# Transformer encoder layer: latent and differential attention, then squared-ReLU feed-forward

A Trainium2 kernel in Tile, and a series of changes to it. Each change is traced through the code, then its result is given.

The kernel runs two kinds of attention for four heads, the output projection over 16 token tiles in `ORDER`, and a feed-forward block whose matrix products use seven block products each instead of eight. TensorE multiplies high and low halves of split operands into eight PSUM banks; ScalarE and VectorE evacuate and split, GpSimd forms block sums, and SP issues the DMAs. SBUF tiles share a fixed number of slots per tag, for instance 8 for `P`, 22 for `W` and 7 for `L`, while `x2D`, `hcD` and `uD` hold intermediates in DRAM. Deferred work sits as generators in `behind_products`; `tick` advances the first one and `drain` empties the list or runs it through a named entry. Semaphores follow from the recorded order of reads and writes, and `ordered`, `behind` and `set_fence` add order on an engine.

## The inputs

The reference program's inputs, by name, type and shape:

~~~text
x: float32 [1, 2048, 1024]
attn_norm_w: float32 [1, 1024]
w_in: float32 [1, 1024, 1984]
q_a_norm_w: float32 [1, 256]
w_uq: float32 [1, 256, 768]
kv_a_norm_w: float32 [1, 128]
w_ukv: float32 [1, 128, 1024]
mla_q_norm_w: float32 [1, 192]
mla_k_norm_w: float32 [1, 192]
diff_q_norm_w: float32 [1, 64]
diff_k_norm_w: float32 [1, 64]
lambda_q1: float32 [1, 64]
lambda_k1: float32 [1, 64]
lambda_q2: float32 [1, 64]
lambda_k2: float32 [1, 64]
diff_out_norm_w: float32 [1, 128]
w_out: float32 [1, 1024, 1024]
mlp_norm_w: float32 [1, 1024]
w_up: float32 [1, 1024, 4096]
w_down: float32 [1, 4096, 1024]
rel_bias: float32 [32, 4]
~~~

## The kernel

This version passes the check below. Parts that the changes do not touch are left out, as marked.

~~~python
import math
import re
from contextlib import ExitStack
import numpy as np
import concourse.bass as bass
import concourse.tile as tile
from concourse import mybir
from concourse._compat import with_exitstack
F32 = mybir.dt.float32
F32R = mybir.dt.float32r
F16 = mybir.dt.float16
BF16 = mybir.dt.bfloat16
AF = mybir.ActivationFunctionType
ALU = mybir.AluOpType
AX = mybir.AxisListType.X
P = 128
S = 2048
D = 1024
NT = S // P
KD = D // P
CQ, CKV, RP = 256, 128, 64
GA = CQ + CKV + RP
IN_W = GA + 3 * 512
H = 4
FF = 4096
NFF = FF // P
EPS = 1e-6
LAM_INIT = 0.8 - 0.6 * math.exp(0.0)
SB, OB = 7, 1
QS = 2.0 ** 11
PS_ = 2.0 ** 12
VS = 2.0 ** 13
NPAIR = NFF // 2
GP = 2
PAIRS = {1: (0, 0), 2: (1, 1), 3: (6, 2), 4: (2, 6), 5: (3, 3), 6: (4, 4), 7: (5, 5)}
TOK = re.compile(r"([a-zA-Z]+?)(\d+)(['\"]?)(\d*)")
def _f(ap):
    return ap.bitcast(F32)
@with_exitstack
def encoder_layer(ctx: ExitStack, tc: tile.TileContext, a, out, stop=None):
    nc = tc.nc
    pool = ctx.enter_context(tc.tile_pool(name="sb", bufs=1))
    work = ctx.enter_context(tc.tile_pool(name="wk", bufs=1))
    psum = ctx.enter_context(tc.tile_pool(name="ps", bufs=1, space=bass.MemoryType.PSUM))
    drp = ctx.enter_context(tc.tile_pool(name="dr", bufs=1, space=bass.MemoryType.DRAM))
    const_pad = 48
    uid = [0]
    def nm(s):
        uid[0] += 1
        return f"{s}_{uid[0]}"
    BUFS = {"L": 7, "W": 22, "P": 8, "X4": 3, "N2": 6}
    def sb(tag, shape, dt=F32):
        return work.tile(shape, dt, tag=tag, name=nm(tag), bufs=BUFS[tag])
    def const(name, shape, dt=F32):
        return pool.tile(shape, dt, tag=name, name=name, bufs=1)
    def small(tag, shape, bufs=2, dt=F32):
        return pool.tile(shape, dt, tag=tag, name=nm(tag), bufs=bufs)
    turn = [0]
    def ps():
        turn[0] += 1
        return pso() if turn[0] % 8 == 0 else ps1()
    def ps1():
        return psum.tile([P, 512], F32, tag="D", name=nm("D"), bufs=SB)
    def pso():
        return psum.tile([P, 512], F32, tag="O", name=nm("O"), bufs=OB)
    def dram(name, shape, dt=F32):
        return drp.tile(shape, dt, tag=name, name=name)
    NOSYNC = mybir.DependencyInfo(mybir.DependencyClass.NoSync, mybir.DependencyReason.DATA)
    last = {}
    def ordered(ins):
        e = ins.ins.engine
        if e in last:
            tc.add_manual_dep(ins.ins, last[e].name, NOSYNC, reason="order")
        last[e] = ins.ins
    fence = {}
    def behind(*ins):
        for i in ins:
            f = fence.get(i.ins.engine)
            if f is not None:
                tc.add_manual_dep(i.ins, f.name, NOSYNC, reason="order")
    def set_fence(*ins):
        for i in ins:
            fence[i.ins.engine] = i.ins
    chain = [True]
    def dma(o, i):
        ins = nc.sync.dma_start(o, i)
        if chain[0]:
            ordered(ins)
    act = nc.scalar.activation
    mm = nc.tensor.matmul
    V = nc.vector
    G = nc.gpsimd
    def split(h, l, src, scale=None):
        hv = _f(h) if h.dtype == F32R else h
        if scale is None:
            return act(h, src, AF.Copy), V.tensor_tensor(l, src, hv, ALU.subtract)
        return act(h, src, AF.Copy, scale=scale), V.scalar_tensor_tensor(l, src, scale, hv, ALU.mult, ALU.subtract)
    def mm3(o, ah, al, bh, bl, first, last, more=False):
        return [
            mm(o, ah, bh, start=first, stop=False, skip_group_check=more),
            mm(o, ah, bl, start=False, stop=False, skip_group_check=more),
            mm(o, al, bh, start=False, stop=last, skip_group_check=more),
        ]
    def gscale(o, i, sc):
        return G.tensor_scalar(o, i, sc, 0.0, ALU.mult, ALU.add)
    root = []
    def rsqrt(o, d, tag, n):
        t = small(tag + "t", [P, n])
        u = small(tag + "u", [P, n])
        V.reciprocal(t, d)
        root.append(act(o, t, AF.Sqrt))
        V.tensor_tensor(u, o, o, ALU.mult)
        V.tensor_tensor(u, u, d, ALU.mult)
        V.tensor_scalar(u, u, -0.5, 1.5, ALU.mult, ALU.add)
        V.tensor_tensor(o, o, u, ALU.mult)
        return t
# ... lines 117 to 120 left out
    W_AT, W_QA, W_KV, W_ML, W_DO = 0, 8, 10, 11, 19
    def vec_setup():
        dma(wvec[:, W_QA : W_QA + 2], a["q_a_norm_w"].rearrange("o (k p) -> p (o k)", p=P))
        dma(wvec[:, W_KV : W_KV + 1], a["kv_a_norm_w"].rearrange("o (k p) -> p (o k)", p=P))
        dma(wvec[:, W_ML : W_ML + 8], a["mlp_norm_w"].rearrange("o (k p) -> p (o k)", p=P))
        dma(wvec[:, W_DO : W_DO + 1], a["diff_out_norm_w"].rearrange("o (k p) -> p (o k)", p=P))
# ... lines 127 to 135 left out
    NORMS = (("mla_q_norm_w", "mla_k_norm_w"), ("diff_q_norm_w", "diff_k_norm_w"))
    wr = []
    def attn_loads():
        wr.append(sb("N2", [P, 2, 256]))
        for j, (q, k) in enumerate(NORMS):
            n = (192, 64)[j]
            o = (0, 192)[j]
# ... lines 143 to 145 left out
    def attn_setup():
        V.tensor_scalar(wf, wvec[:, W_DO : W_DO + 1], 1.0 - LAM_INIT, None, ALU.mult)
        w = wr.pop()
        behind(V.tensor_tensor(w[:, 0, :], w[:, 0, :], w[:, 1, :], ALU.mult))
        mx = small("mx", [P, 8], 1)
        V.tensor_reduce(mx[:, 0:1], w[:, 0, 0:192], AX, ALU.max, apply_absolute_value=True)
        V.tensor_reduce(mx[:, 1:2], w[:, 0, 192:256], AX, ALU.max, apply_absolute_value=True)
        behind(V.tensor_reduce(mx[:, 2:3], rb_b, AX, ALU.max, apply_absolute_value=True))
        V.tensor_scalar(mx[:, 0:1], mx[:, 0:1], 192 ** -0.5, 1e-30, ALU.mult, ALU.max)
        V.tensor_scalar(mx[:, 2:3], mx[:, 2:3], 1.0 / 16, 1e-30, ALU.mult, ALU.max)
        V.scalar_tensor_tensor(mx[:, 1:2], mx[:, 1:2], 64 ** -0.5, mx[:, 2:3], ALU.mult, ALU.max)
        V.tensor_scalar(sig, mx[:, 0:2], QS ** -2, None, ALU.mult)
        V.reciprocal(mx[:, 4:6], mx[:, 0:2])
        V.tensor_scalar(mx[:, 4:6], mx[:, 4:6], QS, None, ALU.mult)
        V.tensor_scalar(wrow[:, 0:192], w[:, 0, 0:192], 192 ** -0.5, mx[:, 4:5], ALU.mult, ALU.mult)
        V.tensor_scalar(wrow[:, 192:256], w[:, 0, 192:256], 64 ** -0.5, mx[:, 5:6], ALU.mult, ALU.mult)
        V.tensor_copy(ebs, mx[:, 5:6])
    def lambda_setup():
        lamv = sb("N2", [P, 4, 64])
        for j, n in enumerate(("lambda_q1", "lambda_k1", "lambda_q2", "lambda_k2")):
            dma(lamv[:, j, :], a[n].rearrange("o d -> (o d)").partition_broadcast(P))
        lamp = sb("N2", [P, 2, 64])
        for j in range(2):
            V.tensor_tensor(lamp[:, j, :], lamv[:, 2 * j, :], lamv[:, 2 * j + 1, :], ALU.mult)
        lams = small("lams", [P, 4], 1)
        V.tensor_reduce(lams[:, 0:2], lamp, AX, ALU.add)
        act(lams[:, 2:4], lams[:, 0:2], AF.Exp)
        V.tensor_tensor(neglam, lams[:, 3:4], lams[:, 2:3], ALU.subtract)
        V.tensor_scalar(neglam, neglam, -LAM_INIT, None, ALU.add)
        V.tensor_scalar(lams[:, 0:1], neglam, -1.0, None, ALU.mult)
        V.tensor_tensor(lams[:, 0:1], lams[:, 0:1], neglam, ALU.max)
        V.tensor_scalar(lams[:, 0:1], lams[:, 0:1], 1.0, None, ALU.max)
        V.tensor_scalar(lams[:, 0:1], lams[:, 0:1], float(S), 1.0, ALU.mult, ALU.add)
        act(lng, lams[:, 0:1], AF.Ln)
        V.tensor_scalar(lng, lng, -1.0, 15 * math.log(2.0), ALU.mult, ALU.add)
    qA = dram("qA", [S, H, 4, P], F16)
    kA = dram("kA", [S, H, 2, P], F16)
    kR = dram("kR", [S, H, P], F16)
    qB = dram("qB", [S, H, 4, P], F16)
    kB = dram("kB", [S, H, 4, P], F16)
    vD = [dram(f"vD{i}", [S, 512]) for i in range(2)]
    bandD = dram("bandD", [H, P * 512])
    oD = [dram(f"oD{i}", [P, 2 * H, P]) for i in range(NT)]
    x2D = [dram(f"x2D{i}", [P, D]) for i in range(NT)]
    hcD = [dram(f"hcD{i}", [P, 7, 2, 512], F16) for i in range(4)]
    uD = [dram(f"uD{g}", [8, P, GP, 7, 2, P], F16) for g in range(NPAIR // GP)]
    x_ap = a["x"].rearrange("b (t p) d -> (b t) p d", p=P)
    def bias_setup():
        rb = small("rb", [P, H], 1)
        G.memset(rb, 0.0)
        dma(rb[0:32, :], a["rel_bias"])
        V.tensor_scalar(rb, rb, ebs, None, ALU.mult)
        oh = sb("N2", [P, 512])
        G.memset(oh, 0.0)
        dma(oh[0:32, :], a["c_onehot"])
        yield
        rbb = sb("N2", [P, H, P])
        V.tensor_copy(rbb, rb.unsqueeze(2).to_broadcast([P, H, P]))
        for h in range(H):
            pt = ps()
            mm(pt, rbb[:, h, :], oh, start=True, stop=True)
            st = sb("N2", [P, 512])
            act(st, pt, AF.Copy, scale=QS)
            dma(bandD[h].rearrange("(p j) -> p j", j=512), st)
        yield
        fv = small("farv", [64, 8], 1)
        V.tensor_scalar(fv[:, 0:4], rb_b[0:64, 15 * H : 16 * H], ebs[0:64], None, ALU.mult)
        V.tensor_scalar(fv[:, 4:8], rb_b[0:64, 31 * H : 32 * H], ebs[0:64], None, ALU.mult)
        fh = small("farh", [64, 8], 1, F16)
        fhf = small("farg", [64, 8], 1)
        fl = small("farl", [64, 8], 1)
        V.tensor_copy(fh, fv)
        V.tensor_copy(fhf, fh)
        V.tensor_tensor(fl, fv, fhf, ALU.subtract)
        tmp = sb("N2", [64, 4, 64])
        msk = tmp[:, 0].rearrange("p (j t) -> p j t", j=4)
        dma(msk, a["c_farmask"])
        e = tmp[:, 1].rearrange("p (h t) -> p h t", h=H)
        w = tmp[:, 3].rearrange("p (h t) -> p h t", h=H)
        for j in range(4):
            v = (fhf, fl)[j % 2][:, 4 * (j // 2) : 4 * (j // 2) + 4]
            o = w if j else e
            G.tensor_tensor(
                o, msk[:, j, :].unsqueeze(1).to_broadcast([64, H, NT]), v.unsqueeze(2).to_broadcast([64, H, NT]), ALU.mult
            )
            if j:
                G.tensor_tensor(e, e, w, ALU.add)
        pt = ps()
        nc.tensor.transpose(pt[0:64, 0:64], tmp[:, 1], ident[0:64, 0:64])
        et = small("faret", [64, 64], 1, F16)
        V.tensor_copy(et, pt[0:64, 0:64])
        kf = tmp[0:NT, 2]
        dma(kf, a["c_far"])
        kh = small("farkh", [NT, 64], 1, F16)
        V.tensor_scalar(kh, kf, QS, None, ALU.mult)
        yield
        for h in range(H):
            for m in range(2):
                for o, src in ((qB, et[NT * h : NT * h + NT]), (kB, kh)):
                    o = o[:, h, 2 * m + 1, 64:P].rearrange("(t p) c -> t p c", p=P)
                    behind(nc.sync.dma_start(o, src.unsqueeze(1).to_broadcast([NT, P, 64])))
                yield
# ... lines 248 to 257 left out
    def split_w(ws, w0):
        for k, (wh, wl, raw) in enumerate(ws):
            split(wh, wl, raw, wvec[:, w0 + k : w0 + k + 1])
    wU = []
    def load_wu():
        for src, n in ((a["w_uq"][0, 0:P, :], 768), (a["w_uq"][0, P : 2 * P, :], 768), (a["w_ukv"][0], D)):
            raw = sb("P", [P, n])
            dma(raw, src)
            wU.append((sb("W", [P, n], F32R), sb("W", [P, n], F32R), raw))
    wB, rawB = {}, {}
    def load_wB(g, q):
        raw = rawB[g, q] = sb("P" if 4 * g + q < 10 else "X4", [P, 2, 512])
        c0 = GA + 512 * g
        dma(raw, w_in[:, 2 * q : 2 * q + 2, c0 : c0 + 512])
# ... lines 272 to 315 left out
    def junk(n):
        return sb("N2", [P, n], BF16)
# ... lines 318 to 413 left out
    def weigh(v, c0, c1):
        w = wrow[:, c0:c1].unsqueeze(1).to_broadcast([P, v.shape[1], c1 - c0])
        G.tensor_tensor(v, v, w, ALU.mult)
    def flat(v):
        return v.rearrange("p a b c -> p (a b c)")
# ... lines 419 to 477 left out
    TAIL = S - 3 * P
# ... lines 479 to 489 left out
    def turn_in(o, src):
        return nc.sync.dma_start_transpose(o, src)
    def load_band(h):
        b = kv[1, h]["band"] = sb("N2", [P, 384])
        dma(b, bandD[h][127 : 127 + 128 * 511].rearrange("(p j) -> p j", j=511)[:, 0:384])
    def load_cols(tiles, c0, c1):
        for t, src in tiles:
            turn_in(t[:, c0:c1].unsqueeze(1), src[c0:c1])
    def raw_v(d, h, q, tag):
        src = vD[d][:, h * P : (h + 1) * P].rearrange("(k p) d -> p k d", p=P)
        raw = sb(tag, [P, 8, P])
        behind(nc.sync.dma_start(raw, src[:, 8 * q : 8 * q + 8, :]))
        return raw
    def split_v(d, h, sl, raw):
        v = sb("W", [P, 8, 2, P], F16)
        split(v[:, :, 0, :], v[:, :, 1, :], raw, vsc[:, 4 * d + h : 4 * d + h + 1])
        sl.setdefault("v", []).append(v)
    def load_q(d, h, g):
        c = slice(512 * g, 512 * g + 512)
        q = sb("X4", [P, 4, 512], F16)
        behind(turn_in(q, (qA, qB)[d][c, h].rearrange("t j c -> t (j c)")))
        return q
    def tile_of(t):
        return (t - 1) % NT
# ... lines 514 to 524 left out
    def split_group(g):
        for q in range(4 if (g, 0) not in wB else 0):
            split_wB(g, q)
    def lower(t):
        if t < NT:
            fr[t] = sweepA_front(xs.pop(t), xT[t])
# ... lines 531 to 606 left out
        def __init__(self, passes, sg, lns, qt, band, sm):
            self.passes, self.sg, self.lns, self.qt, self.band, self.sm = passes, sg, lns, qt, band, sm
            self.nmx = small("nmx", [P, 8], 4)
            self.n = 0
            self.ch = []
            self.p = []
        def scores(self, c):
            s = ps1()
            kc = slice(512 * c, 512 * c + 512)
            for j, (st, mv) in enumerate(self.passes):
                ordered(mm(s, st, mv[:, kc], start=j == 0, stop=j == len(self.passes) - 1))
            self.ch.append(s)
# ... lines 619 to 632 left out
        def shift(self):
            self.nm = small("nm1", [P, 1], 4)
            ordered(V.tensor_reduce(self.nm, self.nmx[:, 0 : self.n], AX, ALU.max, negate=True))
            ordered(V.tensor_scalar(self.nm, self.nm, self.sg, self.lns, ALU.mult, ALU.add))
        def exp(self, c):
            if c % 2 == 0:
                self.p.append(sb("P", [P, 1024]))
            o = self.p[-1][:, 512 * (c % 2) : 512 * (c % 2) + 512]
            last_exp[:] = [act(o, self.ch[c], AF.Exp, bias=self.nm, scale=self.sg, accum_out=self.sm[:, c : c + 1])]
            ordered(last_exp[0])
# ... lines 643 to 672 left out
        def rows(self, d):
            r = self.r[d]
            ordered(G.tensor_tensor(r[:, 0:1], r[:, 0:1], vin[:, H * d + self.h : H * d + self.h + 1], ALU.mult))
        def diff(self, hf):
            p1, p2 = self.soft[1].p[hf], self.soft[2].p[hf]
            ordered(V.scalar_tensor_tensor(p1, p2, self.cc, p1, ALU.mult, ALU.add))
# ... lines 679 to 686 left out
        def lo(self, d, hf):
            c = slice(1024 * hf, 1024 * hf + 1024)
            hl = self.hl[d]
            ordered(G.tensor_tensor(hl[:, 1, c], self.soft[d].p[hf], hl[:, 0, c], ALU.subtract))
        def transpose(self, d):
            self.pT[d] = sb("L", [P, 2 * NT, P], F16)
            set_fence(nc.sync.dma_start_transpose(self.pT[d], self.hl[d].rearrange("p i k -> p (i k)")))
# ... lines 694 to 704 left out
        def store(self, d):
            ob = sb("N2", [P, P])
            ordered(act(ob, self.o[d][:, 0:P], AF.Copy, scale=self.r[d][:, 0:1]))
            dma(oD[self.qt][:, 4 * d + self.h, :], ob)
    PROG = """
# ... lines 710 to 741 left out
    OS = 2.0 ** 9
    def raw_wo(k):
        raw = sb("W", [P, D])
        behind(nc.sync.dma_start(raw, a["w_out"][0, k * P : (k + 1) * P, :]))
        return raw
    def spread(x):
        b = sb("N2", [P, P])
        V.tensor_copy(b, x.to_broadcast([P, P]))
        return b
    def across(o, b, floor=1e-30, pt=None):
        pt = ps1() if pt is None else pt
        ordered(mm(pt[:, 0:P], b, ident, start=True, stop=True))
        V.tensor_reduce(o, pt[:, 0:P], AX, ALU.max)
        V.tensor_scalar(o, o, floor, None, ALU.max)
    def wo_stat(k, raw):
        behind(V.tensor_reduce(wmx[:, k : k + 1], raw, AX, ALU.max, apply_absolute_value=True))
    wob = []
    def wo_front():
        behind(V.tensor_copy(fac[:, 0:H], vin[:, 0:H]))
        V.tensor_scalar(fac[:, H:KD], wf.to_broadcast([P, H]), 1.0 / OS, None, ALU.mult)
        V.tensor_tensor(womx, wmx, fac, ALU.mult)
        V.tensor_reduce(wot[:, 0:1], womx, AX, ALU.max, apply_absolute_value=True)
        wob.append(spread(wot[:, 0:1]))
    def wo_scale():
        across(wot[:, 0:1], wob.pop())
        V.reciprocal(wot[:, 1:2], wot[:, 0:1])
        V.tensor_scalar(wsc, fac, wot[:, 1:2], 2.0 ** 14, ALU.mult, ALU.mult)
        V.tensor_scalar(kin, wot[:, 0:1], 2.0 ** -14, None, ALU.mult)
    def split_wo(k, raw):
        w = sb("W", [P, 2, D], F16)
        behind(*split(w[:, 0], w[:, 1], raw, wsc[:, k : k + 1]))
        wo.append((w[:, 0], w[:, 1]))
# ... lines 774 to 801 left out
    def ml_setup():
        w = wvec[:, W_ML : W_ML + KD]
        V.tensor_reduce(mlx[:, 1:2], w, AX, ALU.max, apply_absolute_value=True)
        across(mlx[:, 0:1], spread(mlx[:, 1:2]))
        V.reciprocal(mlx[:, 1:2], mlx[:, 0:1])
        V.tensor_scalar(w, w, mlx[:, 1:2], 2.0 ** 8, ALU.mult, ALU.mult)
# ... lines 808 to 817 left out
    def out_scale(ot, st):
        V.tensor_scalar(st, st, 1.0 / P, EPS, ALU.mult, ALU.add)
        rs = small("rsO", [P, 4])
        rsqrt(rs, st, "nO", 4)
        behind(root[-1])
        V.tensor_scalar(rs, rs, OS, None, ALU.mult)
        for h in range(H):
            gscale(ot[:, H + h, :], ot[:, H + h, :], rs[:, h : h + 1])
        return ot
    def out_front(ot, first=False):
        mix = sb("W", [P, 2, KD, P], F16)
        mh, ml = mix[:, 0], mix[:, 1]
        for hf in range(2):
            pt = ps()
            for k in range(4):
                ordered(nc.tensor.transpose(pt[:, k * P : (k + 1) * P], ot[:, 4 * hf + k, :], ident))
            h, l = mh[:, 4 * hf : 4 * hf + 4], ml[:, 4 * hf : 4 * hf + 4]
            v = pt.rearrange("p (k c) -> p k c", k=4)
            if first and hf == 0:
                V.tensor_copy(h, v)
                V.tensor_tensor(l, v, h, ALU.subtract)
            else:
                split(h, l, v)
            yield mh, ml
    def out_mid(t, j, mh, ml, hfs=(0, 1)):
        if j == 0 and hfs[0] == 0:
            acc[t] = sb("P", [P, D])
            behind(nc.sync.dma_start(acc[t], x_ap[t]))
        if hfs[0] == 0:
            sums[j] = ps()
        po = sums[j]
        c = slice(512 * j, 512 * j + 512)
        for k in range(4 * hfs[0], 4 * hfs[-1] + 4):
            for i in mm3(po, mh[:, k, :], ml[:, k, :], wo[k][0][:, c], wo[k][1][:, c], k == 0, k == KD - 1):
                ordered(i)
        if hfs[-1]:
            V.scalar_tensor_tensor(acc[t][:, c], po, kin, acc[t][:, c], ALU.mult, ALU.add)
    sums = {}
    ys = {}
    def out_norm(t):
        x2 = acc.pop(t)
        dma(x2D[t], x2)
        act(sb("N2", [P, D], BF16), x2, AF.Square, accum_out=ssq[:, t : t + 1])
        v = small("msX", [P, 1])
        V.tensor_scalar(v, ssq[:, t : t + 1], 1.0 / D, EPS, ALU.mult, ALU.add)
        rs = small("rsX", [P, 1])
        rsqrt(rs, v, "nX", 1)
        ys[t] = x2
        V.tensor_scalar(x2, x2, rs, None, ALU.mult)
    stage = {}
    behind_products, last_step = [], 4 * NPAIR // 2 - 1
    def tick(n):
        for _ in range(n):
            while behind_products:
                try:
                    next(behind_products[0])
                    break
                except StopIteration:
                    behind_products.pop(0)
    def drain(upto=None):
        while behind_products and (upto is None or upto in behind_products):
            tick(1)
    def combine_rows(b1, b2, put):
        b11, b21, b12, b22 = b1[:, 0], b1[:, 1], b2[:, 0], b2[:, 1]
        s = sb("P", [P, 2, 512])
        t1, t2 = s[:, 0], s[:, 1]
        G.tensor_tensor(t1, b12, b11, ALU.subtract)
        put(0, b11)
        yield
        G.tensor_tensor(t2, b22, t1, ALU.subtract)
        put(1, b21)
        yield
        G.tensor_tensor(b12, b22, b12, ALU.subtract)
        put(2, b22)
        yield
        G.tensor_tensor(b21, b21, t2, ALU.subtract)
        put(3, t1)
        yield
        put(4, t2)
        yield
        put(5, b12)
        yield
        put(6, b21)
    def out_back(t):
        y = ys.pop(t)
        if t == 0:
            for i in range(7):
                b = sb("L", [P, 2, 4, 512], F16)
                hT[0, i] = b[:, 0], b[:, 1]
        st = stage[t] = sb("P", [P, 2, 512])
        for hf in range(2):
            pt = ps()
            for k in range(4):
                c = 4 * hf + k
                ordered(nc.tensor.transpose(pt[:, k * P : (k + 1) * P], y[:, c * P : (c + 1) * P], ident))
            for k in range(4):
                c = W_ML + 4 * hf + k
                act(st[:, hf, k * P : k * P + P], pt[:, k * P : k * P + P], AF.Copy, scale=wvec[:, c : c + 1])
        if t < 8:
            return
        tq = t % 4
        def put(i, x):
            if t < 12:
                split(hT[0, i][0][:, tq], hT[0, i][1][:, tq], x)
            else:
                o = sb("N2", [P, 2, 512], F16)
                split(o[:, 0], o[:, 1], x)
                dma(hcD[tq][:, i].rearrange("p l c -> p (l c)"), o.rearrange("p l c -> p (l c)"))
        behind_products.append(combine_rows(stage.pop(t - 8), stage.pop(t), put))
    ORDER = [t for i in range(8) for t in (i, i + 8)]
    def out_proj():
        order = ORDER
        ot = {0: out_scale(*loaded)}
        last_wo = raww + [raw_wo(KD - 1)]
        front = out_front(ot.pop(0), True)
        mix = next(front)
        for j in range(2):
            out_mid(order[0], j, *mix, (0,))
        for k, raw in enumerate(last_wo):
            split_wo(KD - 2 + k, raw)
        yield
        next(front)
        ot[1] = out_scale(*out_load(order[1]))
        for i, t in enumerate(order):
            if i + 2 < NT:
                ot[i + 2] = out_scale(*out_load(order[i + 2]))
            hfs = (0, 1)[i == 0 :]
            out_mid(t, 0, *mix, hfs)
            tick(2)
            nxt = list(out_front(ot.pop(i + 1))) if i + 1 < NT else [None]
            if i >= 2:
                out_back(order[i - 2])
            tick(1)
            out_mid(t, 1, *mix, hfs)
            mix = nxt[-1]
            if i == 1:
                ml_setup()
            out_norm(t)
            tick(2)
            if i == 3:
                down_load(0, "W")
            if i == 4:
                behind_products.append(down_max(0))
            for p, j in enumerate((4, 7, 13)):
                if i == j:
                    up_load(p, "W" if p < 2 else "X4")
                if i == j + 1:
                    behind_products.append(up_stat(p))
                if i == j + 3 and p < 2:
                    up_scale(p)
                    behind_products.append(up_weights(p))
            yield
        out_back(order[-2])
    SLOT = (0, 1, 5, 2, 3, 4, 6)
    raws, sqs, wup = {}, {}, {}
    rawd, dmx, dsc = {}, {}, {}
    def up_load(p, tag):
        raws[p] = [sb(tag, [P, 2, 512]) for _ in range(2)]
        for i, r in enumerate(raws[p]):
            f = 2 * p + i
            dma(r.rearrange("p h (k f) -> p (h k) f", f=P), w_up[:, :, f * P : (f + 1) * P])
    def up_stat(p):
        q = sqs[p] = sb("N2", [P, 2 * P], BF16)
        for i, r in enumerate(raws[p]):
            sq = sb("N2", [P, KD, P], BF16)
            act(sq, r.rearrange("p h (k f) -> p (h k) f", f=P), AF.Square)
            yield
            with nc.allow_low_precision("a bound"):
                V.tensor_reduce(q[:, i * P : i * P + P], sq.rearrange("p k f -> p f k"), AX, ALU.add)
    def up_scale(p, pt=None):
        pt = ps() if pt is None else pt
        ordered(mm(pt[:, 0 : 2 * P], onesb, sqs[p], start=True, stop=True))
        t = small("usc", [P, 4])
        V.tensor_reduce(t[:, 0:1], pt[:, 0 : 2 * P], AX, ALU.max)
        V.tensor_scalar(t[:, 0:1], t[:, 0:1], 1.02, 1e-12, ALU.mult, ALU.max)
        V.reciprocal(t[:, 1:2], t[:, 0:1])
        c = cwt[:, p : p + 1]
        act(c, t[:, 1:2], AF.Sqrt, scale=2.0 ** 26)
        V.reciprocal(t[:, 2:3], c)
        V.tensor_tensor(gpt[:, p : p + 1], t[:, 2:3], t[:, 2:3], ALU.mult)
    def up_weights(p):
        ra, rb_ = raws.pop(p)
        w = wup[p] = [sb("W", [P, 2, 2, 512], F16) for _ in range(4)]
        c = cwt[:, p : p + 1]
        w1b, w2b, w1a, w2a = rb_[:, 0], rb_[:, 1], ra[:, 0], ra[:, 1]
        s = sb("N2", [P, 512])
        G.tensor_tensor(s, w1b, w2b, ALU.add)
        split(w[0][:, :, 0], w[0][:, :, 1], ra, c)
        yield
        G.tensor_tensor(w1b, w1a, w1b, ALU.subtract)
        split(w[1][:, 0, 0], w[1][:, 0, 1], s, c)
        yield
        G.tensor_tensor(s, s, w1a, ALU.subtract)
        split(w[2][:, :, 0], w[2][:, :, 1], rb_, c)
        yield
        G.tensor_tensor(w2a, w2a, s, ALU.subtract)
        split(w[1][:, 1, 0], w[1][:, 1, 1], s, c)
        yield
        split(w[3][:, 0, 0], w[3][:, 0, 1], w2a, c)
    def down_load(g, tag):
        n = 2 if tag == "L" else 1
        ts = [sb(tag, [P, n, 2, 512]) for _ in range(2 * GP // n)]
        rawd[g] = [ts[i // n][:, i % n] for i in range(2 * GP)]
        for i, r in enumerate(rawd[g]):
            f = 2 * GP * g + i
            dma(r.rearrange("p h c -> p (h c)"), a["w_down"][0, f * P : (f + 1) * P, :])
    def down_max(g):
        m = dmx[g] = small("dmx", [P, 2 * GP])
        for i, r in enumerate(rawd[g]):
            V.tensor_reduce(m[:, i : i + 1], r.rearrange("p h c -> p (h c)"), AX, ALU.max, apply_absolute_value=True)
            yield
        if g == 0:
            rawd.pop(g)
    qnext = []
    VQ = (2, 6, 10, 15)
    prev = prev2 = None
    for h in range(H):
        ahead = loads(h + 1) if h + 1 < H else iter(())
        for qt in range(NT):
            n = NT * h + qt
            if qt % 4 == 0 and n:
                qs = qnext.pop(), load_q(1, h, qt // 4)
            fetch = [lambda: next(ahead, None), lambda: None]
            if qt % 4 == 2 and n + 2 < NT * H:
                fetch[1] = lambda: qnext.append(load_q(0, *divmod(n // 4 + 1, 4)))
            if h == H - 1:
                fetch[0] = lambda: wo_step(qt)
            if h == H - 1 and qt == NT - 1:
                loaded = out_load(ORDER[0])
            cur = Step(h, qt, list(qs), [kv[d, h] for d in range(2)])
            run(PROG, (cur, prev, prev2), fetch)
            prev2, prev = prev, cur
            if h == 0 and qt == 0:
                v_scales()
                for i in range(4):
# ... lines 1053 to 1058 left out
    for _ in range(2):
        run(PROG, (None, prev, prev2))
        prev2, prev = prev, None
        next(rest)
    for _ in rest:
        pass
    out_ap = out.rearrange("b (t p) d -> (b t) p d", p=P)
    def block(bank, lefts, rights, first):
        n = len(lefts)
        for k, ((ah, al), (bh, bl)) in enumerate(zip(lefts, rights)):
            for i in mm3(bank, ah, al, bh, bl, first and k == 0, k == n - 1, not first):
                ordered(i)
    US = 2.0 ** -19
    drain()
    bank = [ps() for _ in range(8)]
    def up_step(n, c, p, hook, per):
        X, Y, Z = bank[3 * (n % 2) : 3 * (n % 2) + 3]
        w = wup[p]
        def prod(bank, n, first):
            ia, ib = PAIRS[n]
            s, i = divmod(SLOT[ia], 2)
            bh, bl = hT[c, ib]
            block(
                bank,
                [(w[s][:, i, 0, k * P : k * P + P], w[s][:, i, 1, k * P : k * P + P]) for k in range(4)],
                [(bh[:, :, k * P : k * P + P], bl[:, :, k * P : k * P + P]) for k in range(4)],
                first,
            )
        ca, cb = sb("X4", [P, 2, 512]), sb("P", [P, 2, 512])
        u11, u21, u12, u22 = ca[:, 0], ca[:, 1], cb[:, 0], cb[:, 1]
        def square(x):
            act(x, x, AF.Relu)
            act(x, x, AF.Square)
        prod(X, 1, True)
        act(u11, X, AF.Copy, scale=US)
        tick(per)
        prod(Z, 5, True)
        act(u22, Z, AF.Copy, scale=US)
        tick(per)
        prod(X, 6, False)
        act(u12, X, AF.Copy, scale=US)
        tick(per)
        prod(Y, 2, True)
        V.scalar_tensor_tensor(u11, Y, US, u11, ALU.mult, ALU.add)
        square(u11)
        tick(per)
        prod(X, 7, False)
        V.scalar_tensor_tensor(u22, X, US, u22, ALU.mult, ALU.add)
        square(u22)
        tick(per)
        hook()
        prod(Z, 3, False)
        V.scalar_tensor_tensor(u12, Z, US, u12, ALU.mult, ALU.add)
        V.scalar_tensor_tensor(u12, u12, 0.0, u12, ALU.max, ALU.mult)
        tick(per)
        prod(X, 4, False)
        act(u21, X, AF.Relu, scale=US)
        act(u21, u21, AF.Square)
        tick(per)
        behind_products.insert(len(behind_products) if n == last_step else 0, up_rest(c, p, ca, cb))
    def up_rest(c, p, ca, cb):
        u11, u21, u12, u22 = ca[:, 0], ca[:, 1], cb[:, 0], cb[:, 1]
        s = sb("P", [P, 2, 512])
        dst = uD[p // GP][4 * c : 4 * c + 4, :, p % GP].rearrange("t p i l c -> p t (i l c)")
        def put(i, x, n=2):
            o = sb("P" if n == 2 else "N2", [P, 4, n, 2, P], F16)
            h, l = (o[:, :, :, j].rearrange("p t i c -> p i t c") for j in range(2))
            v = x.rearrange("p i (t c) -> p i t c", t=4)
            act(h, v, AF.Copy)
            V.tensor_tensor(l, v, h, ALU.subtract)
            dma(dst[:, :, 2 * P * i : 2 * P * (i + n)], o.rearrange("p t i l c -> p t (i l c)"))
        G.tensor_tensor(s[:, 0], u12, u22, ALU.add)
        G.tensor_tensor(u12, u11, u12, ALU.subtract)
        G.tensor_tensor(s[:, 1], s[:, 0], u11, ALU.subtract)
        yield
        put(4, cb)
        yield
        put(2, s)
        yield
        put(0, ca)
        G.tensor_tensor(u21, u21, s[:, 1], ALU.subtract)
        yield
        put(6, ca[:, 1:2], 1)
    def down_front(g):
        m = dmx[g]
        for q in range(GP):
            V.tensor_scalar(m[:, 2 * q : 2 * q + 2], m[:, 2 * q : 2 * q + 2], gpt[:, GP * g + q : GP * g + q + 1], None, ALU.mult)
        t = small("dmt", [P, 1])
        V.tensor_reduce(t, m, AX, ALU.max)
        dsc[g] = spread(t)
    def down_scale(g):
        o = small("dsc", [P, GP + 3])
        across(o[:, GP : GP + 1], dsc[g], pt=bank[6 if g == 0 else 0])
        V.reciprocal(o[:, GP + 1 : GP + 2], o[:, GP : GP + 1])
        V.tensor_scalar(o[:, 0:GP], gpt[:, GP * g : GP * g + GP], o[:, GP + 1 : GP + 2], 2.0 ** 13, ALU.mult, ALU.mult)
        V.tensor_scalar(o[:, GP + 1 : GP + 2], o[:, GP : GP + 1], mlx[:, 0:1], 2.0 ** 9, ALU.mult, ALU.mult)
        V.tensor_scalar(o[:, GP + 2 : GP + 3], o[:, GP + 1 : GP + 2], mlx[:, 0:1], None, ALU.mult)
        dsc[g] = o
    wdn = {}
    def down_weights(g):
        t = [sb("L", [P, 2, GP, 2, 512], F16) for _ in range(3)] + [sb("W", [P, 1, GP, 2, 512], F16)]
        w = wdn[g] = [t[s // 2][:, s % 2] for s in SLOT]
        r = rawd.pop(g)
        sums = [sb("X4", [P, 2, 512]) for _ in range(GP)]
        def put(q, i, x):
            c = dsc[g][:, q : q + 1]
            split(w[i][:, q, 0], w[i][:, q, 1], x, c)
        for j in range(7):
            for q in range(GP):
                ra, rb_ = r[2 * q : 2 * q + 2]
                b11, b12, b21, b22 = ra[:, 0], ra[:, 1], rb_[:, 0], rb_[:, 1]
                t1, t2 = sums[q][:, 0], sums[q][:, 1]
                if j == 0:
                    G.tensor_tensor(t1, b12, b11, ALU.subtract)
                elif j == 1:
                    G.tensor_tensor(t2, b22, t1, ALU.subtract)
                elif j == 2:
                    G.tensor_tensor(b12, b22, b12, ALU.subtract)
                elif j == 4:
                    G.tensor_tensor(b21, b21, t2, ALU.subtract)
                put(q, *((0, b11), (3, t1), (4, t2), (1, b21), (5, b12), (2, b22), (6, b21))[j])
                yield
    us = {}
    def down_u(g, taus, tag="P"):
        for t in taus:
            if tag == "L":
                u = sb("L", [P, GP, 7, 2, P], F16)
                us[t] = [u[:, q] for q in range(GP)]
            else:
                us[t] = [sb(tag, [P, 7, 2, P], F16) for _ in range(GP)]
            for q, u in enumerate(us[t]):
                dma(u.rearrange("p i l c -> p (i l c)"), uD[g][t, :, q].rearrange("p i l c -> p (i l c)"))
    accs = {}
    def down_accs(taus):
        for t in taus:
            accs[t] = []
            for tt in (t, t + 8):
                x = sb("W", [P, D])
                dma(x, x2D[tt])
                accs[t] += [x[:, 0:512], x[:, 512:D]]
    TURN = ({"X": 0, "Z": 2, "Y": 4}, {"X": 6, "Z": 4, "Y": 2})
    def down_steps(g, n, taus, hook):
        part = {}
        bk = {(t, b): bank[TURN[n % 2][b] + i] for i, t in enumerate(taus) for b in "XYZ"}
        w, lam = wdn[g], dsc[g][:, GP + 2 : GP + 3]
        def prod(t, name, n, first):
            ia, ib = PAIRS[n]
            u, s = us[t], SLOT[ia]
            block(
                bk[t, name],
                [(u[q][:, s, 0], u[q][:, s, 1]) for q in range(GP)],
                [(w[ib][:, q, 0], w[ib][:, q, 1]) for q in range(GP)],
                first,
            )
        def keep(t, name, to):
            part[t, to] = x = sb("N2", [P, 512])
            act(x, bk[t, name], AF.Copy, scale=lam)
        def add(t, name, to):
            x = accs[t][to]
            V.scalar_tensor_tensor(x, bk[t, name], lam, x, ALU.mult, ALU.add)
            if (t, to) in part:
                G.tensor_tensor(x, x, part.pop((t, to)), ALU.add)
        for name, n, first, then, to in (
            ("X", 1, True, keep, 0),
            ("Z", 5, True, keep, 3),
            ("X", 6, False, keep, 1),
            ("Y", 2, True, add, 0),
            ("X", 7, False, add, 3),
            ("Z", 3, False, add, 1),
            ("X", 4, False, add, 2),
        ):
            if n == 4:
                hook()
            for t in taus:
                prod(t, name, n, first)
                then(t, name, to)
                tick(1)
    steps = [(p, c) for c in range(2) for p in range(4)]
    steps += [(p, c) for p in range(4, NPAIR - 2) for c in range(2)]
    steps += [(p, c) for c in range(2) for p in range(NPAIR - 2, NPAIR)]
    fresh = [p if i < 8 or (p, 0) == (p, c) else None for i, (p, c) in enumerate(steps)] + [None] * 3
    scaled, made = {0, 1}, {}
    last_step = len(steps) - 1
    for n, (p, c) in enumerate(steps):
        nxt, nxt2, nxt3 = fresh[n + 1 : n + 4]
        if n in made:
            drain(made[n])
        if n == 1:
            drain(made["tokens"])
            for i in range(7):
                b = hT[1, i] = [sb("W", [P, 4, 512], F16) for _ in range(2)]
                for l in range(2):
                    for tq in range(4):
                        dma(b[l][:, tq], hcD[tq][:, i, l])
        if n and nxt is not None:
            made[n + 1] = up_weights(nxt)
            behind_products.insert(0, made[n + 1])
        if n == 2:
            down_front(0)
        if n == last_step - 1:
            down_load(0, "L")
        if n == last_step:
            made["down"] = down_weights(0)
            behind_products.append(made["down"])
            down_u(0, (0, 1), "L")
        def hook():
            if n == 0:
                out_back(ORDER[-1])
                made["tokens"] = behind_products.pop()
                behind_products.insert(0, made["tokens"])
            if nxt3 is not None:
                up_load(nxt3, "P")
                if nxt3 not in sqs:
                    made[nxt3, "stat"] = up_stat(nxt3)
                    behind_products.append(made[nxt3, "stat"])
            if n == 3:
                down_scale(0)
        up_step(n, c, p, hook, 4 if n in (0, last_step) else 2)
        if nxt2 is not None and nxt2 not in scaled:
            if (nxt2, "stat") in made:
                drain(made[nxt2, "stat"])
            up_scale(nxt2, bank[6 + n % 2])
            scaled.add(nxt2)
        if (p, 0) not in steps[n + 1 :] and (p, 1) not in steps[n + 1 :] or n < 8:
            wup.pop(p)
    hT.clear()
    NG = NPAIR // GP
    TS = [(0, 1), (2, 3), (4, 5), (6, 7)]
    for g in range(NG):
        drain(made["down"])
        for i, taus in enumerate(TS):
            if g == 0:
                down_accs(taus)
            if i < 3 or g + 1 < NG:
                down_u(*((g, TS[i + 1]) if i < 3 else (g + 1, TS[0])))
            if g + 1 < NG:
                if i == 0:
                    down_load(g + 1, "W")
                if i == 2:
                    made["down"] = down_weights(g + 1)
                    behind_products.append(made["down"])
            def hook():
                if i == 1 and g + 1 < NG:
                    drain()
                    down_front(g + 1)
                    down_scale(g + 1)
            down_steps(g, i, taus, hook)
            if i == 0 and g + 1 < NG:
                behind_products.append(down_max(g + 1))
            if g == NG - 1:
                for t in taus:
                    for j, x in enumerate(accs[t]):
                        dma(out_ap[t + 8 * (j // 2)][:, 512 * (j % 2) : 512 * (j % 2) + 512], x)
        wdn.pop(g)
_INS = [
    "x", "attn_norm_w", "w_in", "q_a_norm_w", "w_uq", "kv_a_norm_w", "w_ukv", "mla_q_norm_w", "mla_k_norm_w",
    "diff_q_norm_w", "diff_k_norm_w", "lambda_q1", "lambda_k1", "lambda_q2", "lambda_k2", "diff_out_norm_w",
    "w_out", "mlp_norm_w", "w_up", "w_down", "rel_bias",
]
def _shape_constants():
# ... lines 1319 to 1348 left out
def kernel(**inputs):
# ... lines 1350 to 1357 left out
    for name, v in given.items():
        arrays[f"in_{name}_dram"] = v
        args[name] = nc.dram_tensor(f"in_{name}_dram", v.shape, _mybir.dt.from_np(v.dtype), kind="ExternalInput").ap()
    out = nc.dram_tensor("out_0_dram", (1, S, D), F32, kind="ExternalOutput").ap()
# ... lines 1362 to 1366 left out
~~~

## The check

Each version is built for the chip and then run in the instruction-level simulator with its race detector on. The run must end, and the outputs must be finite and agree with the reference within bounds. A version can fail by a data race (a PSUM bank conflict among them), a semaphore race, a deadlock, NaN or inf, wrong values, a read of memory that it has not written, or a refusal by the build. The simulator fills memory that was never written with NaN and refuses most reads of bytes that still belong to an earlier tile. Tile gives a tile its slot at its first write; tiles of one tag take their slots in the order in which the code first writes them, while other ready work may be reordered; a deadlock over slots is found when the kernel is built.

## Change 1, to the kernel above

~~~diff
--- before.py
+++ after.py
@@ -1237,6 +1237,12 @@
     steps += [(p, c) for p in range(4, NPAIR - 2) for c in range(2)]
     steps += [(p, c) for c in range(2) for p in range(NPAIR - 2, NPAIR)]
     fresh = [p if i < 8 or (p, 0) == (p, c) else None for i, (p, c) in enumerate(steps)] + [None] * 3
+    for i in range(7):
+        b = [sb("W", [P, 4, 512], F16) for _ in range(2)]
+        hT[1, i] = b
+        for l in range(2):
+            for tq in range(4):
+                dma(b[l][:, tq], hcD[tq][:, i, l])
     scaled, made = {0, 1}, {}
     last_step = len(steps) - 1
     for n, (p, c) in enumerate(steps):
@@ -1266,6 +1272,11 @@
                 out_back(ORDER[-1])
                 made["tokens"] = behind_products.pop()
                 behind_products.insert(0, made["tokens"])
+            if nxt2 is not None and nxt2 not in scaled:
+                if (nxt2, "stat") in made:
+                    drain(made[nxt2, "stat"])
+                up_scale(nxt2, bank[6 + n % 2])
+                scaled.add(nxt2)
             if nxt3 is not None:
                 up_load(nxt3, "P")
                 if nxt3 not in sqs:
@@ -1274,11 +1285,6 @@
             if n == 3:
                 down_scale(0)
         up_step(n, c, p, hook, 4 if n in (0, last_step) else 2)
-        if nxt2 is not None and nxt2 not in scaled:
-            if (nxt2, "stat") in made:
-                drain(made[nxt2, "stat"])
-            up_scale(nxt2, bank[6 + n % 2])
-            scaled.add(nxt2)
         if (p, 0) not in steps[n + 1 :] and (p, 1) not in steps[n + 1 :] or n < 8:
             wup.pop(p)
     hT.clear()
~~~

The change adds loads of `hcD` into `hT[1, i]` ahead of the step loop, keeping those at `n == 1`, and moves the `up_scale` call for `nxt2` from after `up_step` into `hook`. Two things are to be checked: whether every part of `hcD` is written before the added loads read it, and whether the 22 slots of tag `W` serve both sets of `hT[1, i]` and `wup` without deadlock.

`ORDER` ends in 7, 15, and `out_proj` calls `out_back` up to `order[-2]`, which is 7. Tokens 12, 13 and 14 have then queued their `combine_rows`, and the `drain()` above `bank` issues all of it, so `hcD[0]` to `hcD[2]` are stored. Token 15 has `tq` 3 and is the only writer of `hcD[3]`; its `out_back(ORDER[-1])` stands in `hook` at `n == 0`.

The added loop stands ahead of the step loop. Its load from `hcD[3]` has no earlier writer to wait for, and the later store waits for the load instead. Already at `i` 0 and `l` 0 every element read is unwritten NaN.

Tag `W` holds the 14 added tiles and the eight of `wup[0]` and `wup[1]`, 22 in all. At `n == 1` the names `hT[1, i]` are rebound, so the first 14 have no reader and free their slots once loaded; `up_weights(2)` takes the four of `wup[0]`. No circle arises. No product sees the early tiles, so a chip would be unharmed; only the rule against reading unwritten memory is broken.

Verdict: it produces NaN or inf.

Result: the version produced NaN or inf.

~~~text
NonfiniteError: hcD3_118 has 65536 nan elements, 100%
~~~

## Change 2, to the kernel above

~~~diff
--- before.py
+++ after.py
@@ -1266,6 +1266,11 @@
                 out_back(ORDER[-1])
                 made["tokens"] = behind_products.pop()
                 behind_products.insert(0, made["tokens"])
+            if nxt2 is not None and nxt2 not in scaled:
+                if (nxt2, "stat") in made:
+                    drain(made[nxt2, "stat"])
+                up_scale(nxt2, bank[6 + n % 2])
+                scaled.add(nxt2)
             if nxt3 is not None:
                 up_load(nxt3, "P")
                 if nxt3 not in sqs:
@@ -1274,11 +1279,6 @@
             if n == 3:
                 down_scale(0)
         up_step(n, c, p, hook, 4 if n in (0, last_step) else 2)
-        if nxt2 is not None and nxt2 not in scaled:
-            if (nxt2, "stat") in made:
-                drain(made[nxt2, "stat"])
-            up_scale(nxt2, bank[6 + n % 2])
-            scaled.add(nxt2)
         if (p, 0) not in steps[n + 1 :] and (p, 1) not in steps[n + 1 :] or n < 8:
             wup.pop(p)
     hT.clear()
~~~

The change moves the `drain` and `up_scale` calls for `nxt2` from after `up_step` into `hook`, ahead of `up_load(nxt3, "P")`. Two things are to be checked: whether `sqs[nxt2]` is fully written by `up_stat` before the matmul in `up_scale` reads it, and whether the tag `P` tiles all get slots without a cycle of waits.

`hook` at step `n - 1` loads the pair that is `nxt2` at step `n` and appends its `up_stat`, which ends at its third `next`. The ten ticks before a hook clear `up_weights` and `up_rest` in nine, so the four ticks after it finish `up_stat`. In step 0 `combine_rows` goes first and leaves one reduction of `up_stat(3)`, which the ninth tick of step 1 issues. `up_stat(2)` had ended before the `drain()` above `bank`. Both reductions into `sqs[nxt2]` are thus recorded before the matmul, which waits for them. Its bank is 6 or 7, while `X`, `Y`, `Z` use 0 to 5.

`up_scale` takes no tag `P` tile, and the moved `drain` finds its generator gone, so the order of first writes in `P` is unchanged. When `cb` is written, four `raws`, the previous `cb` and itself make six. `up_weights` frees two; `s` and one `o` at a time make six again. At `up_load` two `raws`, `cb` and two new tiles make five. Step 0 peaks at six. Eight slots always suffice.

Verdict: it passes the check.

Result: the version passed the check.

## Change 3, on top of change 2

~~~diff
--- before.py
+++ after.py
@@ -862,8 +862,8 @@
         V.tensor_scalar(v, ssq[:, t : t + 1], 1.0 / D, EPS, ALU.mult, ALU.add)
         rs = small("rsX", [P, 1])
         rsqrt(rs, v, "nX", 1)
-        ys[t] = x2
-        V.tensor_scalar(x2, x2, rs, None, ALU.mult)
+        y = ys[t] = sb("P", [P, D])
+        V.tensor_scalar(y, x2, rs, None, ALU.mult)
     stage = {}
     behind_products, last_step = [], 4 * NPAIR // 2 - 1
     def tick(n):
@@ -1237,22 +1237,26 @@
     steps += [(p, c) for p in range(4, NPAIR - 2) for c in range(2)]
     steps += [(p, c) for c in range(2) for p in range(NPAIR - 2, NPAIR)]
     fresh = [p if i < 8 or (p, 0) == (p, c) else None for i, (p, c) in enumerate(steps)] + [None] * 3
+    for i in range(7):
+        b = [sb("W", [P, 4, 512], F16) for _ in range(2)]
+        hT[1, i] = b
+        for l in range(2):
+            for tq in range(4):
+                dma(b[l][:, tq], hcD[tq][:, i, l])
     scaled, made = {0, 1}, {}
     last_step = len(steps) - 1
     for n, (p, c) in enumerate(steps):
         nxt, nxt2, nxt3 = fresh[n + 1 : n + 4]
         if n in made:
             drain(made[n])
-        if n == 1:
-            drain(made["tokens"])
-            for i in range(7):
-                b = hT[1, i] = [sb("W", [P, 4, 512], F16) for _ in range(2)]
-                for l in range(2):
-                    for tq in range(4):
-                        dma(b[l][:, tq], hcD[tq][:, i, l])
         if n and nxt is not None:
             made[n + 1] = up_weights(nxt)
-            behind_products.insert(0, made[n + 1])
+            behind_products.append(made[n + 1])
+        if nxt3 is not None:
+            up_load(nxt3, "P")
+            if nxt3 not in sqs:
+                made[nxt3, "stat"] = up_stat(nxt3)
+                behind_products.append(made[nxt3, "stat"])
         if n == 2:
             down_front(0)
         if n == last_step - 1:
@@ -1264,8 +1268,7 @@
         def hook():
             if n == 0:
                 out_back(ORDER[-1])
-                made["tokens"] = behind_products.pop()
-                behind_products.insert(0, made["tokens"])
+                tick(1)
             if nxt2 is not None and nxt2 not in scaled:
                 if (nxt2, "stat") in made:
                     drain(made[nxt2, "stat"])
~~~

The change gives `out_norm` a separate tile for `y`, loads `hT[1, i]` before the step loop, issues `up_load` before `up_step`, and appends `up_weights` to `behind_products`. Two things are to be checked: whether the eight slots of tag `P` hold `y` and the earlier `raws` without deadlock, and whether every part of `hcD` is written before the loads into `hT[1, i]` read it.

The last `y` is read by `out_back(ORDER[-1])` in the hook of step 0, so no `y` holds a slot later. `hook` still contains `up_load(nxt3, "P")`, so pairs load twice. At `n == 5` tag `P` holds two `raws[2]`, two `raws[3]` and the `cb` of step 4. The early `up_load(4, "P")` adds two that `up_stat(4)` must read, and `s` of `up_rest` is the eighth. `put(4, cb)` then needs a ninth slot for `o`.

`cb` and `s` wait for `put(4, cb)` and `put(2, s)`. `raws[2]` waits for `up_weights(2)`, now queued behind `up_rest`. Its `N2` tile `s` must follow the `N2` tile of `put(6, ca[:, 1:2], 1)`, which needs the subtraction on `u21`. That waits for `put(0, ca)`, whose `o` follows the blocked one. `up_stat(4)` also needs later `N2` tiles, and `raws[3]` waits for `up_weights(3)`, queued only at `n == 6`. The circle closes; `down_load(0, "L")` starves behind `hT[0, i]`.

`hcD[3]`, first stored in that step 0 hook, is also loaded before it is written. The build stops at the deadlock before anything is simulated.

Verdict: it deadlocks.

Result: the version deadlocked.

~~~text
DeadlockException: Deadlock detected!
Tile L_4473_26758 (needed by I-26760, InstDMACopy from kernel.py::86) is waiting for a slot of tag 'L' of pool 'wk' (bufs=7); all of that tag's slots are held by L_3681_20400, L_3682_20401, L_3683_20402, L_3684_20403, L_3685_20404, L_3686_20405, L_3687_20406.
Tile P_4137_23239 (needed by I-23240, InstActivation from kernel.py::1127) is waiting for a slot of tag 'P' of pool 'wk' (bufs=8); all of that tag's slots are held by P_4113_23029, P_4114_23030, P_4119_23074, P_4130_23184, P_4131_23185, P_4132_23216, P_4133_23217, P_4136_23235.
If the tiles on a line above must be live at the same time, raise bufs= for their tag or give some of them another tag.
  line 1365, in kernel: with _tile.TileContext(nc, schedule_with_timeline_sim=True) as tc:
~~~

## Change 4, on top of change 2

~~~diff
--- before.py
+++ after.py
@@ -862,8 +862,8 @@
         V.tensor_scalar(v, ssq[:, t : t + 1], 1.0 / D, EPS, ALU.mult, ALU.add)
         rs = small("rsX", [P, 1])
         rsqrt(rs, v, "nX", 1)
-        ys[t] = x2
-        V.tensor_scalar(x2, x2, rs, None, ALU.mult)
+        y = ys[t] = sb("P", [P, D])
+        V.tensor_scalar(y, x2, rs, None, ALU.mult)
     stage = {}
     behind_products, last_step = [], 4 * NPAIR // 2 - 1
     def tick(n):
~~~

The change makes `out_norm` write the normalised rows to a new tag `P` tile `y` instead of scaling `x2` in place. Two things are to be checked: whether the eight slots of tag `P` hold `acc`, `ys`, `stage` and the tiles of `combine_rows` without a cycle of waits, and whether `x2D[t]` receives the unscaled rows while `out_back` reads the scaled ones.

In iteration `i` of `out_proj`, `out_mid` writes `acc[t]`, `out_back(order[i - 2])` writes a `stage` tile after reading the older `y`, and `out_norm` writes the new `y`. At the `stage` write two `y` and one `acc` are live; at the `y` write the previous `y`, `acc` and the new `y` are, again three. Five ticks per iteration advance `combine_rows`, which ends at its seventh `next`. With `down_max`, `up_stat` and `up_weights` queued between, at most one `combine_rows` has its `s` and two `stage` tiles while the next `stage` exists, which is four more.

The peak is seven of eight, for instance at `i == 6`. Throughout `out_proj` the tiles of tag `P` that still have a later reader fit in the eight slots, so no wait on tag `P` points forward there.

`dma(x2D[t], x2)` and the `AF.Square` pass read `x2`, which nothing overwrites now, so `x2D[t]` holds the unscaled rows that `down_accs` loads. `ys[t]` is bound to `y`, written by `V.tensor_scalar(y, x2, rs, None, ALU.mult)`. `out_back` pops it, and its transposes wait for that write.

Verdict: it passes the check.

Result: the version passed the check.

## Change 5, to the kernel above

~~~diff
--- before.py
+++ after.py
@@ -187,7 +187,7 @@
     bandD = dram("bandD", [H, P * 512])
     oD = [dram(f"oD{i}", [P, 2 * H, P]) for i in range(NT)]
     x2D = [dram(f"x2D{i}", [P, D]) for i in range(NT)]
-    hcD = [dram(f"hcD{i}", [P, 7, 2, 512], F16) for i in range(4)]
+    hcD = [dram(f"hcD{i}", [2, P, 4, 512], F16) for i in range(7)]
     uD = [dram(f"uD{g}", [8, P, GP, 7, 2, P], F16) for g in range(NPAIR // GP)]
     x_ap = a["x"].rearrange("b (t p) d -> (b t) p d", p=P)
     def bias_setup():
@@ -922,7 +922,7 @@
             else:
                 o = sb("N2", [P, 2, 512], F16)
                 split(o[:, 0], o[:, 1], x)
-                dma(hcD[tq][:, i].rearrange("p l c -> p (l c)"), o.rearrange("p l c -> p (l c)"))
+                dma(hcD[i][:, :, tq].rearrange("l p c -> p l c"), o)
         behind_products.append(combine_rows(stage.pop(t - 8), stage.pop(t), put))
     ORDER = [t for i in range(8) for t in (i, i + 8)]
     def out_proj():
@@ -1002,6 +1002,50 @@
         w1b, w2b, w1a, w2a = rb_[:, 0], rb_[:, 1], ra[:, 0], ra[:, 1]
         s = sb("N2", [P, 512])
         G.tensor_tensor(s, w1b, w2b, ALU.add)
+        G.tensor_tensor(w1b, w1a, w1b, ALU.subtract)
+        split(w[0][:, :, 0], w[0][:, :, 1], ra, c)
+        yield
+        split(w[1][:, 0, 0], w[1][:, 0, 1], s, c)
+        G.tensor_tensor(s, s, w1a, ALU.subtract)
+        yield
+        split(w[2][:, :, 0], w[2][:, :, 1], rb_, c)
+        G.tensor_tensor(w2a, w2a, s, ALU.subtract)
+        yield
+        split(w[1][:, 1, 0], w[1][:, 1, 1], s, c)
+        yield
+        split(w[3][:, 0, 0], w[3][:, 0, 1], w2a, c)
+    rawd, dmx, dsc = {}, {}, {}
+    def up_load(p, tag):
+        raws[p] = [sb(tag, [P, 2, 512]) for _ in range(2)]
+        for i, r in enumerate(raws[p]):
+            f = 2 * p + i
+            dma(r.rearrange("p h (k f) -> p (h k) f", f=P), w_up[:, :, f * P : (f + 1) * P])
+    def up_stat(p):
+        q = sqs[p] = sb("N2", [P, 2 * P], BF16)
+        for i, r in enumerate(raws[p]):
+            sq = sb("N2", [P, KD, P], BF16)
+            act(sq, r.rearrange("p h (k f) -> p (h k) f", f=P), AF.Square)
+            yield
+            with nc.allow_low_precision("a bound"):
+                V.tensor_reduce(q[:, i * P : i * P + P], sq.rearrange("p k f -> p f k"), AX, ALU.add)
+    def up_scale(p, pt=None):
+        pt = ps() if pt is None else pt
+        ordered(mm(pt[:, 0 : 2 * P], onesb, sqs[p], start=True, stop=True))
+        t = small("usc", [P, 4])
+        V.tensor_reduce(t[:, 0:1], pt[:, 0 : 2 * P], AX, ALU.max)
+        V.tensor_scalar(t[:, 0:1], t[:, 0:1], 1.02, 1e-12, ALU.mult, ALU.max)
+        V.reciprocal(t[:, 1:2], t[:, 0:1])
+        c = cwt[:, p : p + 1]
+        act(c, t[:, 1:2], AF.Sqrt, scale=2.0 ** 26)
+        V.reciprocal(t[:, 2:3], c)
+        V.tensor_tensor(gpt[:, p : p + 1], t[:, 2:3], t[:, 2:3], ALU.mult)
+    def up_weights(p):
+        ra, rb_ = raws.pop(p)
+        w = wup[p] = [sb("W", [P, 2, 2, 512], F16) for _ in range(4)]
+        c = cwt[:, p : p + 1]
+        w1b, w2b, w1a, w2a = rb_[:, 0], rb_[:, 1], ra[:, 0], ra[:, 1]
+        s = sb("N2", [P, 512])
+        G.tensor_tensor(s, w1b, w2b, ALU.add)
         split(w[0][:, :, 0], w[0][:, :, 1], ra, c)
         yield
         G.tensor_tensor(w1b, w1a, w1b, ALU.subtract)
@@ -1071,7 +1115,7 @@
     US = 2.0 ** -19
     drain()
     bank = [ps() for _ in range(8)]
-    def up_step(n, c, p, hook, per):
+    def up_step(n, c, p, hook, more):
         X, Y, Z = bank[3 * (n % 2) : 3 * (n % 2) + 3]
         w = wup[p]
         def prod(bank, n, first):
@@ -1091,30 +1135,29 @@
             act(x, x, AF.Square)
         prod(X, 1, True)
         act(u11, X, AF.Copy, scale=US)
-        tick(per)
+        tick(2)
         prod(Z, 5, True)
         act(u22, Z, AF.Copy, scale=US)
-        tick(per)
+        tick(2)
         prod(X, 6, False)
         act(u12, X, AF.Copy, scale=US)
-        tick(per)
+        tick(more)
         prod(Y, 2, True)
         V.scalar_tensor_tensor(u11, Y, US, u11, ALU.mult, ALU.add)
         square(u11)
-        tick(per)
         prod(X, 7, False)
         V.scalar_tensor_tensor(u22, X, US, u22, ALU.mult, ALU.add)
         square(u22)
-        tick(per)
+        tick(2)
         hook()
         prod(Z, 3, False)
         V.scalar_tensor_tensor(u12, Z, US, u12, ALU.mult, ALU.add)
         V.scalar_tensor_tensor(u12, u12, 0.0, u12, ALU.max, ALU.mult)
-        tick(per)
+        tick(more)
         prod(X, 4, False)
         act(u21, X, AF.Relu, scale=US)
         act(u21, u21, AF.Square)
-        tick(per)
+        tick(more + 1)
         behind_products.insert(len(behind_products) if n == last_step else 0, up_rest(c, p, ca, cb))
     def up_rest(c, p, ca, cb):
         u11, u21, u12, u22 = ca[:, 0], ca[:, 1], cb[:, 0], cb[:, 1]
@@ -1131,12 +1174,12 @@
         G.tensor_tensor(u12, u11, u12, ALU.subtract)
         G.tensor_tensor(s[:, 1], s[:, 0], u11, ALU.subtract)
         yield
-        put(4, cb)
-        yield
-        put(2, s)
-        yield
         put(0, ca)
         G.tensor_tensor(u21, u21, s[:, 1], ALU.subtract)
+        yield
+        put(4, cb)
+        yield
+        put(2, s)
         yield
         put(6, ca[:, 1:2], 1)
     def down_front(g):
@@ -1174,9 +1217,9 @@
                     G.tensor_tensor(t2, b22, t1, ALU.subtract)
                 elif j == 2:
                     G.tensor_tensor(b12, b22, b12, ALU.subtract)
-                elif j == 4:
+                put(q, *((0, b11), (1, b21), (2, b22), (3, t1), (4, t2), (5, b12), (6, b21))[j])
+                if j == 3:
                     G.tensor_tensor(b21, b21, t2, ALU.subtract)
-                put(q, *((0, b11), (3, t1), (4, t2), (1, b21), (5, b12), (2, b22), (6, b21))[j])
                 yield
     us = {}
     def down_u(g, taus, tag="P"):
@@ -1248,8 +1291,7 @@
             for i in range(7):
                 b = hT[1, i] = [sb("W", [P, 4, 512], F16) for _ in range(2)]
                 for l in range(2):
-                    for tq in range(4):
-                        dma(b[l][:, tq], hcD[tq][:, i, l])
+                    dma(b[l].rearrange("p t c -> p (t c)"), hcD[i][l].rearrange("p t c -> p (t c)"))
         if n and nxt is not None:
             made[n + 1] = up_weights(nxt)
             behind_products.insert(0, made[n + 1])
~~~

The change re-lays `hcD`, inserts another set of `up_*` definitions ahead of the existing ones, and alters tick counts and the `put` order in `up_rest` and `down_weights`. Two things are to be checked: whether each `put` reads `u21` and `b21` on the correct side of their in-place subtractions, and whether tags `P` and `L`, first written in the new order, get slots without deadlock.

In `up_rest`, `put(0, ca)` comes before the subtraction on `u21` and `put(6, ca[:, 1:2], 1)` after it; `u12` is updated before `put(4, cb)`. In `down_weights`, `b21` is put into slot 1 at `j` 1, reduced by `t2` after the put at `j` 3, and put into slot 6 at `j` 6. The inserted definitions are rebound by the later ones. Each `hcD[i]` gets stores at `tq` 0 to 3; token 15's `combine_rows` needs seven of the nine ticks after the hook of step 0, ahead of the loads at `n == 1`.

Eight ticks now precede a usual hook. `up_weights` ends at the fifth, and by the eighth `up_rest` has only its `N2` put left. Tag `P` peaks at six when `cb` is written: four `raws` and two `cb`. At `up_load` it holds five.

The seven `hT[0, i]` are last read in step 29. Tag `L` then takes two tiles from `down_load`, two from `down_u` and three from `down_weights`, seven of seven. Those three are now written as `t[0]`, `t[2]`, `t[1]`, but all are live together. Later groups load into `W` and `P`, so `wdn[g]` and `wdn[g + 1]` need six.

Verdict: it passes the check.

Result: the version passed the check.
